# A change to a kernel

A Trainium2 kernel in raw Bass. Each change is traced through the code before it is run; then its result is given, and at the end why.

## The inputs

From the reference program:

~~~python
D_MODEL = 1024
BATCH = 1
SEQ = 512
DEPTH = 2
N_MIXERS = 2
N_POOL_LAYERS = (DEPTH + 1) // 2
N_ATTN_LAYERS = DEPTH // 2
POOL_WINDOWS = (2, 4, 8, 16)
N_POOL_GROUPS = len(POOL_WINDOWS)
POOL_GC = D_MODEL // N_POOL_GROUPS
HEAD_DIM = 64
N_HEADS = D_MODEL // HEAD_DIM
N_KV_HEADS = 4
N_GROUPS = N_HEADS // N_KV_HEADS
WINDOW = 128
BLOCK = 128
QKV_DIM = (N_HEADS + 2 * N_KV_HEADS) * HEAD_DIM
D_FF = 2816
CONV_W = 3
RMS_EPS = 1e-6
DEPTH_2 = 1
N_MIXERS_2 = 4
D_FF_2 = 4 * D_MODEL
CONV_KERNEL = 31
SHORT_CONV = 3
FOX_HEADS = 16
FOX_HEAD_DIM = D_MODEL // FOX_HEADS
Q_BLOCK = 128
GLA_HEADS = 4
GLA_DK = D_MODEL // 2
GLA_DV = D_MODEL
GLA_DK_HEAD = GLA_DK // GLA_HEADS
GLA_DV_HEAD = GLA_DV // GLA_HEADS
GLA_GATE_RANK = 16
GLA_TAU = 16.0
GLA_CHUNK = 64
_drawn_inputs = setup_inputs
def setup_inputs(seed=0):
    out = dict(first_inputs(seed))
    for name, value in second_inputs(seed + 1).items():
        if name != "x":
            out[name + "_2"] = value
    return out
def setup_inputs(seed=0):
    import zlib
    import numpy as np
    out = dict(_drawn_inputs(seed))
    spreads = {}
    factors = {'attn_b_qkv': 3.691,
     'attn_sinks': 3.156,
     'ffn_conv_b': 3.04,
     'a_b_in_2': 4.511,
     'a_ln_b_2': 5.132,
     'a_b_out_2': 3.093}
    for name, (base, spread) in spreads.items():
        noise = np.random.default_rng([zlib.crc32(name.encode()), seed]).standard_normal(out[name].shape)
        drawn = base * np.exp(spread * noise) if base else spread * noise
        out[name] = jnp.asarray(drawn.astype(out[name].dtype))
    for name, factor in factors.items():
        out[name] = (out[name] * factor).astype(out[name].dtype)
    return out
~~~

## The kernel

This version passes the check below. Parts that the changes do not touch are left out, as marked.

~~~python
from contextlib import ExitStack
import numpy as np
import concourse.bass as bass
from concourse import mybir
F32 = mybir.dt.float32
F32R = mybir.dt.float32r
ALU = mybir.AluOpType
ACT = mybir.ActivationFunctionType
AX_X = mybir.AxisListType.X
P = 128
D = 1024
T = 512
C = D // P
NBLK = T // P
EPS = 1e-6
WINDOWS = (2, 4, 8, 16)
PAD = max(WINDOWS)
HEADS, KV, HD = 16, 4, 64
REP = HEADS // KV
FF_PAIRS = 2816 // P
FF_PARTS = (8, 8, 6)
MLP_PARTS = (8, 8, 8, 8)
TAPS = 31
PE_TAPS = (8, 7, 6, 6, 6, 6, 11, 12)
DIAGS = 3
POOL_TAPS = (11, 11, 11, 11, 11, 11, 10, 5)
LATE_TAPS = (4, 5, 6, 6, 6, 6, 1, 0)
PARTS = 6
SLOTS = 4
AHEAD = 3
KT = 8
MASKED = -1.0e30
OVERLAY = 17584
MIX_STEPS = 16
VEC_PARTS = [("pool_b", C), ("pool_scale", C), ("g_mix0", C), ("g_mix1", C), ("g_ffn0", C), ("g_ffn1", C),
             ("g_final", C), ("g_mix2", C), ("g_mlp2", C), ("b_qkv", 12), ("b_in", 2 * C), ("conv_b", C),
             ("ln_g", C), ("ln_b", C), ("b_out", C), ("sinks", HEADS), ("glu", 2 * FF_PAIRS * 8),
             ("conv_w", C * TAPS)]
VEC = {}
_at = 0
for _name, _n in VEC_PARTS:
    VEC[_name] = _at
    _at += _n
VEC_COLS = _at
CST_DIST, CST_INV, CST_ID = 0, 2 * P, 2 * P + PAD
CST_COLS = CST_ID + P
SLOPE = [float(np.float32(2.0 ** (-8.0 / HEADS * (h + 1)))) for h in range(HEADS)]
QKV_ORDER = (8, 10, 0, 1, 2, 3, 9, 11, 4, 5, 6, 7)
FIRST_UNITS = 6
STEPS = [(pr, n, ih) for pr in range(2) for n in range(NBLK) for ih in range(2)]
QKV_SLOT_TILES, WO_SLOT_TILES = 7, 8
WO_SLOT = 7
WO_HALVES = [(kh, th, c) for kh in range(2) for th in range(2) for c in range(C)]
SPLIT_SLOT = {0: (9,), 1: (10,), 2: (11,), 4: (12,), 5: (13,), 6: (14,), 7: (15,), 12: (16,), 13: (17,), 14: (18,), 15: (19,)}
QKV_EVICT_SLOT = {1: 6, 3: 8}
QKV_EVICT_EARLY = {3: 7, 5: 9, 6: 10, 7: 11}
QKV_OUT_SLOT = {2: 6, 3: 7, 4: 8, 5: 9, 6: 10, 7: 11}
V1_SLOT = 4
HALF_SLOT = 16
class Phase:
    def __init__(self, name, weights, units, tiles, unit, chain):
        self.name, self.weights, self.units, self.tiles = name, weights, units, tiles
        self.unit, self.chain = unit, chain
        self.end_chain = chain + (2 * units if name == "pool" else units)
def plan(w):
    phases, unit, chain = {}, 0, 0
    def add(name, weights, units, tiles):
        nonlocal unit, chain
        phases[name] = ph = Phase(name, weights, units, tiles, unit, chain)
        unit, chain = unit + units, ph.end_chain
    def add_mlp(kind, parts, per_part):
        order = [("up", 0)]
        for q in range(1, len(parts)):
            order += [("up", q), ("down", q - 1)]
        order.append(("down", len(parts) - 1))
        for what, q in order:
            if what == "up":
                add(f"{kind}_up{q}", w[f"{kind}_up{q}"], per_part * parts[q], C)
            else:
                add(f"{kind}_down{q}", w[f"{kind}_down{q}"], C, parts[q])
# ... lines 81 to 89 left out
def row(t, c):
    if isinstance(c, int):
        return t[:, c, :]
    return t[:, bass.ds(c, 1), :].rearrange("p o n -> p (o n)")
def col(t, e):
    return t[:, e:e + 1] if isinstance(e, int) else t[:, bass.ds(e, 1)]
def run(eng, step, n, peel_first=False, peel_last=False):
    lo, hi = int(peel_first), n - int(peel_last)
    if peel_first:
        step(0)
    if hi - lo == 1:
        step(lo)
    elif hi > lo:
        with eng.Fori(lo, hi) as i:
            step(i)
    if peel_last:
        step(n - 1)
def build(nc, xT, vec_in, cst_in, w_in, out):
    ph, UNITS, CHAINS = plan(w_in)
    order = list(ph.values())
    with ExitStack() as ctx:
        def sb(name, shape, dt=F32, scope=ctx):
            return scope.enter_context(nc.sbuf_tensor(name, shape, dt))
        def sem(name):
            return ctx.enter_context(nc.semaphore(name))
# ... lines 115 to 130 left out
        with ExitStack() as own:
            ohi = sb("ohi", [P, C, T], F32R, own)
        with ExitStack() as own:
            qkvT = sb("qkvT", [P, 12, T], F32, own)
            olo = sb("olo", [P, C, T], F32R, own)
            vt = sb("vt", [P, NBLK, 2, P], F32, own)
            prob = sb("prob", [P, 3, REP, 2 * P], F32, own)
            pT = sb("pT", [P, 2, 2, REP * P], F32, own)
            stat = sb("stat", [P, 6, NBLK * KV, REP], F32, own)
        with ExitStack() as own:
            ylo = sb("ylo", [P, C, T], F32R, own)
            yhi = sb("yhi", [P, C, T], F32R, own)
        with ExitStack() as own:
            hv = sb("hv", [P, C, T], F32, own)
            hc = sb("hc", [P, 2, TAPS - 1 + T], F32, own)
            dg = sb("dg", [P, DIAGS, max(PE_TAPS) * P], F32, own)
            tapped = sb("tapped", [P, PARTS, T], F32, own)
        sb("overlay", [P, OVERLAY])
        res = sb("res", [P, C, T])
        raw = sb("raw", [P, SLOTS, KT * P])
        vec = sb("vec", [P, VEC_COLS])
        cst = sb("cst", [P, CST_COLS])
        ones = sb("ones", [P, P])
        eps = sb("eps", [P, 5])
        gfm = sb("gfm", [P, C])
        pbs = sb("pbs", [P, C])
        q_scale = sb("q_scale", [P, C])
        r1 = sb("r1", [P, T])
        rms = sb("rms", [P, T])
        rinv = sb("rinv", [P, T])
# ... lines 161 to 163 left out
        tmp = sb("tmp", [P, 4, T])
        gate = sb("gate", [P, 2, T])
        prod = sb("prod", [P, 2, T])
        bank = [ctx.enter_context(nc.psum_tensor(f"bank{b}", [P, T], F32)) for b in range(8)]
        acc = bank[0:4]
# ... lines 169 to 177 left out
        chain_done = sem("chain_done")
        acc_free = sem("acc_free")
# ... lines 180 to 214 left out
        pT_done = sem("pT_done")
        pT_ready = sem("pT_ready")
        pv_done = sem("pv_done")
        p_scaled = sem("p_scaled")
        o_hi = sem("o_hi")
        o_lo = sem("o_lo")
        x2_ready = sem("x2_ready")
        sig_ready = sem("sig_ready")
        hc_ready = sem("hc_ready")
        diag_ready = sem("diag_ready")
        conv_done = sem("conv_done")
        tapped_ready = sem("tapped_ready")
        tapped_steps = sem("tapped_steps")
        tap_steps = sem("tap_steps")
        late_steps = sem("late_steps")
        hv_ready = sem("hv_ready")
        mean_done = sem("mean_done")
        xc_ready = sem("xc_ready")
        xcsq_ready = sem("xcsq_ready")
# ... lines 234 to 241 left out
        ident = cst[:, CST_ID:CST_ID + P]
        def v(name, e=0):
            return col(vec, VEC[name] + e)
        qb, qs = pbs, q_scale
        dist = cst[:, CST_DIST:CST_DIST + 2 * P]
        def o_at(t, s):
            pr, n, ih = STEPS[s]
            return t[:, 4 * pr:4 * pr + 4, n * P:(n + 1) * P].rearrange("p (h i) q -> p h i q", h=2)[:, :, ih, :]
        def wo_unit_end(j):
            return WO_HALVES[j][1] == 1 and WO_HALVES[j][2] % 2 == 1
        def wo_ends(j):
            return sum(wo_unit_end(i) for i in range(j + 1))
        def wait_wo_evicted(eng, j):
            if wo_unit_end(j):
                eng.wait_ge(acc_free, ph["wo"].chain + wo_ends(j))
            else:
                eng.wait_ge(wo_free, j + 1 - wo_ends(j))
        def square_of(c):
            return sq[:, c] if c < 2 else tmp[:, c - 2] if c < 6 else gate[:, c - 6]
        on = slice(PAD, PAD + P + PAD)
        NORMS = ["pool", "ffn0", "qkv", "ffn1", "ain", "mlp"]
        GAIN = {"pool": "g_mix0", "ffn0": "g_ffn0", "qkv": "g_mix1", "ffn1": "g_ffn1", "mlp": "g_mlp2"}
        X = {"ffn0": 0, "qkv": C, "ffn1": 2 * C, "ain": 4 * C, "mlp": 5 * C}
        SS = {"ffn0": 1, "qkv": 10, "ffn1": 19, "ain": 36, "mlp": 36 + 17}
        SQ = {"ffn0": 0, "qkv": 8, "ffn1": 16, "ain": 32, "mlp": 48}
        ND = {"ffn0": 0, "qkv": 1, "ffn1": 2, "ain": 3, "mlp": 5}
        RR = {"pool": 0, "ffn0": 1, "qkv": 2, "ffn1": 3, "ain": 4, "mlp": 7}
        pair0, act0 = {}, {}
        pairs = acts = 0
# ... lines 271 to 278 left out
        def used(unit):
            return 2 * unit + 2 if isinstance(unit, int) and unit < 4 else unit + 5
        def loads(base, i, k):
            return 16 * (i + (base + k) // SLOTS + 1)
        block = ctx.enter_context(nc.Block())
        @block.sync
        def _(sp):
            def load(p, i, k):
                unit = p.unit + SLOTS * i + k
                if isinstance(unit, int) and unit < SLOTS:
                    free, at = None, unit - p.unit
                elif isinstance(i, int):
                    free, at = unit - SLOTS + 1, SLOTS * i + k
                else:
                    free, at = sp.snap(unit - SLOTS + 1), sp.snap(SLOTS * i + k)
                if free is None and k:
                    sp.wait_ge(x_in[k], 16)
                src = p.weights[at] if isinstance(at, int) else \
                    p.weights[bass.ds(at, 1)].rearrange("o p n -> p (o n)")
                if free is not None:
                    sp.wait_ge(lo_done, free)
                sp.dma_start(raw[:, k, 0:p.tiles * P], src).then_inc(w_loaded[k], 16)
            def load_qkv(p, e):
                sp.wait_ge(lo_done, p.unit + e - SLOTS + 1)
                sp.dma_start(raw[:, e % SLOTS, :], p.weights[QKV_ORDER[e]]).then_inc(w_loaded[e % SLOTS], 16)
            def load_wo(p, e):
                kh, c = e // SLOTS, 2 * (e % SLOTS)
                sp.wait_ge(lo_done, p.unit + e - SLOTS + 1)
                sp.dma_start(raw[:, e % SLOTS, :].rearrange("p (c n) -> p c n", c=2),
                             p.weights[c:c + 2, :, 4 * kh * P:4 * (kh + 1) * P].rearrange("c p n -> p c n"))\
                    .then_inc(w_loaded[e % SLOTS], 16)
            for p in order:
                if p.name in ("qkv", "wo"):
                    for e in range(p.units):
                        (load_qkv if p.name == "qkv" else load_wo)(p, e)
                else:
                    run(sp, lambda i: [load(p, i, k) for k in range(SLOTS)], p.units // SLOTS)
            last = ph["mlp_down3"]
            for c in range(C):
                sp.wait_ge(acc_free, last.chain + c + 1)
                sp.dma_start(out[:, c, :], res[:, c, :]).then_inc(stored, 16)
            sp.wait_ge(stored, 16 * C)
        @block.gpsimd
        def _(pool):
            pool.wait_ge(setup, 1)
            pool.wait_ge(cst_loaded, 16)
            nc.gpsimd.tensor_copy(near[:, 0, PAD:PAD + P], ident).then_inc(near_steps, 1)
            for g in range(4):
                pool.wait_ge(near_steps, g + 2)
# ... lines 328 to 330 left out
            def add_squares(name):
                per = 2 if name == "ain" else 1
                for n in range(per * C):
                    which, buf = (n % 2, n % 2) if name == "ain" else (0, n % 2)
                    pool.wait_ge(sq_ready, SQ[name] + n + 1)
                    pool.wait_ge(ssum_ready, SS[name] + n + 1)
                    nc.gpsimd.tensor_tensor(ssum[:, which, :], ssum[:, which, :], sq[:, buf, :], ALU.add)\
                        .then_inc(ssum_ready, 1)
            add_squares("ffn0")
            add_squares("qkv")
            for s in range(len(STEPS)):
# ... lines 342 to 344 left out
                nc.gpsimd.tensor_tensor(a, a, stat[:, 5, s, :].rearrange("p (i o) -> p i o", o=1)
                                        .broadcast_to([P, REP, 2 * P - k0]), ALU.mult).then_inc(p_scaled, 1)
            for m in range(2 * C):
                at = slice(m // C * 2 * P, (m // C + 1) * 2 * P)
# ... lines 349 to 370 left out
        def _(pe):
            def three(out_, hi, lo, mh, ml, first, last):
                nc.tensor.matmul(out_, hi, mh, start=first, stop=False)
                nc.tensor.matmul(out_, hi, ml, start=False, stop=False)
                return nc.tensor.matmul(out_, lo, mh, start=False, stop=last)
            def chain(p, i, k, hi, lo):
                chain_no = p.chain + SLOTS * i + k
                pe.wait_ge(lo_done, p.unit + SLOTS * i + k + 1)
                pe.wait_ge(acc_free, chain_no - 3)
                for t in range(p.tiles):
                    w = slice(t * P, (t + 1) * P)
                    mm = three(acc[k][:], whi[:, k, w], wlo[:, k, w], hi[:, t, :], lo[:, t, :],
                               t == 0, t == p.tiles - 1)
                mm.then_inc(chain_done, 1)
            def first_chains(name, norm_name, n=2):
                p = ph[name]
# ... lines 387 to 400 left out
            def sum_features(name, which=0):
                adds = 17 if name in ("ain", "ffn1") else 9
                pe.wait_ge(ssum_ready, SS[name] + adds)
                if which == 0:
                    pe.wait_ge(rms_ready, RR[name])
                nc.tensor.matmul(norm[which][:], ones[:], ssum[:, which, :], start=True, stop=True)\
                    .then_inc(norm_done, 1)
            def project(name, first, peel_last=False):
                p = ph[name]
                def step(i):
                    peeled = first is not None and isinstance(i, int) and i == 0
                    n = 2 if peeled else 0
                    if peeled:
                        first_chains(name, first, n)
                    for k in range(n, SLOTS):
                        chain(p, i, k, xh, xl)
                run(pe, step, p.units // SLOTS - int(peel_last), peel_first=first is not None)
            def down(name, buf, acts_before):
                p = ph[name]
                pe.wait_ge(act_lo, acts_before + p.tiles)
                run(pe, lambda i: [chain(p, i, k, ahi[:, buf], alo[:, buf]) for k in range(SLOTS)],
                    C // SLOTS)
            def feed_forward(kind, parts):
                for q in range(len(parts)):
                    project(f"{kind}_up{q}", kind if q == 0 else None)
                    if q:
                        down(f"{kind}_down{q - 1}", (q - 1) % 2, act0[f"{kind}_up{q - 1}"])
                q = len(parts) - 1
                down(f"{kind}_down{q}", q % 2, act0[f"{kind}_up{q}"])
# ... lines 430 to 443 left out
            def token_sums(g):
                pe.wait_ge(pair_summed, g + 1)
                for b in range(NBLK):
                    mm = nc.tensor.matmul(norm[0][:, 0:NBLK], square_of(2 * g)[:, b * P:(b + 1) * P], pick[:, b, :],
                                          start=(g == 0 and b == 0), stop=(g == 3 and b == NBLK - 1))
                if g == 3:
                    mm.then_inc(sqsum_done, 1)
# ... lines 451 to 480 left out
            def keys(n):
                return P if n == 0 else 0
# ... lines 483 to 496 left out
            def transposes(s):
                n = STEPS[s][1]
                pe.wait_ge(p_scaled, s + 1)
                if s >= 1:
                    pe.wait_ge(pT_ready, s)
                for b in range(keys(n) // P, 2):
                    for j in range(REP):
                        mm = nc.tensor.transpose(bank[4 + b][:, j * P:(j + 1) * P],
                                                 prob[:, s % 3, j, b * P:(b + 1) * P], ident)
                mm.then_inc(pT_done, 1)
# ... lines 507 to 521 left out
            def value_transposes(pr):
                pe.wait_ge(qkv_ready, 8 if pr else 2)
                if pr:
                    pe.wait_ge(v_ready, 1)
                for n in range(NBLK):
                    mm = nc.tensor.transpose(bank[7][:, n * P:(n + 1) * P],
                                             qkvT[:, 10 + pr, n * P:(n + 1) * P], ident)
                mm.then_inc(vT_done, 1)
            def qkv_tile(x):
                u, t = FIRST_UNITS + x // C, x % C
                k, w = u % SLOTS, slice(t * P, (t + 1) * P)
                if t == 0:
                    pe.wait_ge(lo_done, p.unit + u + 1)
                    pe.wait_ge(acc_free, p.chain + u - 1)
                mm = three(acc[u % 2][:], whi[:, k, w], wlo[:, k, w], xh[:, t, :], xl[:, t, :], t == 0, t == C - 1)
                if t == C - 1:
                    mm.then_inc(chain_done, 1)
            def wo_tile(x):
                j, t = x // 4, x % 4
# ... lines 541 to 546 left out
                if t == 0:
                    pe.wait_ge(lo_done, unit + 1)
                    pe.wait_ge(o_lo, 8 * kh + 4 * th + 4)
                    if j < 2:
                        pe.wait_ge(acc_free, wo.chain - 1 + j)
                    elif last_pass and c in (2, 3):
                        pe.wait_ge(biased, REP * len(STEPS))
                    else:
                        wait_wo_evicted(pe, j - 4 if last_pass and c >= 4 else j - 2)
                mm = three(at[:, 0:2 * P], whi[:, k, w], wlo[:, k, w], ohi[:, 4 * kh + t, tok_],
                           olo[:, 4 * kh + t, tok_], t == 0, t == 3)
                if t == 3:
                    mm.then_inc(chain_done if wo_unit_end(j) else wo_done, 1)
            qkv_left, wo_left = iter(range(8 * (12 - FIRST_UNITS))), iter(range(4 * len(WO_HALVES)))
            def dense(s):
                if s < WO_SLOT:
                    for _, x in zip(range(QKV_SLOT_TILES), qkv_left):
                        qkv_tile(x)
                else:
                    for _ in range(WO_SLOT_TILES):
                        wo_tile(next(wo_left))
# ... lines 568 to 586 left out
                if s:
                    dense(s)
            for x in wo_left:
                wo_tile(x)
            wait_wo_evicted(pe, len(WO_HALVES) - 3)
            feed_forward("ffn1", FF_PARTS)
            p = ph["ain"]
            def convolve(c):
                b = c % 2
                pe.wait_ge(hc_ready, c + 2)
                pe.wait_ge(diag_ready, c + 1)
                if c >= 2:
                    pe.wait_ge(hv_ready, c - 1)
                for k in range(PE_TAPS[c]):
                    w = slice(k * P, (k + 1) * P)
                    mm = nc.tensor.matmul(bank[6 + b][:], dg[:, c % DIAGS, w], hc[:, b, k:k + T],
                                          start=(k == 0), stop=(k == PE_TAPS[c] - 1))
                mm.then_inc(conv_done, 1)
            def feature_sum(c):
                if c == 0:
                    pe.wait_ge(rms_ready, RR["ain"] + 2)
                pe.wait_ge(hv_ready, c + 1)
                mm = nc.tensor.matmul(norm[0][:], ones[:], hv[:, c, :], start=(c == 0), stop=(c == C - 1))
                if c == C - 1:
                    mm.then_inc(mean_done, 1)
            for c in range(C):
# ... lines 613 to 628 left out
            pe.wait_ge(lo_done, p.unit + 2)
            pe.wait_ge(acc_free, p.chain - 2)
            for t in range(C):
                pe.wait_ge(ln_lo, t + 1)
                w = slice(t * P, (t + 1) * P)
                for k in range(2):
                    mm = three(acc[k][:], whi[:, k, w], wlo[:, k, w], yhi[:, t, :], ylo[:, t, :],
                               t == 0, t == C - 1)
                    if t == C - 1:
                        mm.then_inc(chain_done, 1)
            for k in range(2, p.units):
                chain(p, k // SLOTS, k % SLOTS, yhi, ylo)
            feed_forward("mlp", MLP_PARTS)
        @block.scalar
        def _(act):
            def split_hi(base, i, k, tiles=KT):
                if isinstance(i, int) and base + SLOTS * i + k >= UNITS:
                    return
                s, unit = k % SLOTS, base + SLOTS * i + k
                act.wait_ge(w_loaded[s], loads(base, i, k))
                if not (isinstance(unit, int) and unit < SLOTS):
                    act.wait_ge(chain_done, used(unit - SLOTS))
                nc.scalar.activation(whi[:, s, 0:tiles * P], raw[:, s, 0:tiles * P], ACT.Copy)\
                    .then_inc(hi_done, 1)
            def prepare(name, c, buf, reads_done):
# ... lines 654 to 657 left out
                if name in SS:
                    act.wait_ge(ssum_ready, SS[name] + (1 + 2 * c if name == "ain" else c))
                if reads_done:
                    act.wait_ge(chain_done, reads_done)
                nc.scalar.activation(row(xh, c), row(res, c), ACT.Copy, scale=gain).then_inc(xh_ready, 1)
                if name == "ain":
                    nc.scalar.activation(sq[:, 0, :], row(res, c), ACT.Square).then_inc(sq_ready, 1)
# ... lines 665 to 668 left out
            def root(name, which=0):
                act.wait_ge(norm_done, ND[name] + 1)
                nc.scalar.activation(rms[:], norm[which][:], ACT.Sqrt, scale=1.0 / D, bias=eps[:, 0:1])\
                    .then_inc(rms_ready, 1)
            def finish(name, norm_name, reads_done):
                p = ph[name]
                def step(i):
                    for k in range(SLOTS):
                        split_hi(p.unit, i, k + AHEAD)
                        act.wait_ge(acc_free, p.chain + SLOTS * i + k + 1)
                        prepare(norm_name, SLOTS * i + k, k % 2, reads_done)
                run(act, step, C // SLOTS)
            def plain(name, peel_last=False):
                p = ph[name]
                run(act, lambda i: [split_hi(p.unit, i, k + AHEAD) for k in range(SLOTS)], p.units // SLOTS,
                    peel_last=peel_last)
# ... lines 685 to 709 left out
            def mlp_up(name, buf, first, buffer_free):
                p, act_base = ph[name], act0[name]
                def step(i):
                    for k in range(SLOTS):
                        split_hi(p.unit, i, k + AHEAD)
                        if first and isinstance(i, int) and i == 0 and k == 0:
                            root(first)
                        act.wait_ge(prod_ready, act_base + SLOTS * i + k + 1)
                        act.wait_ge(chain_done, buffer_free)
                        nc.scalar.activation(row(ahi[:, buf], SLOTS * i + k), tmp[:, k, :], ACT.Copy)\
                            .then_inc(act_hi, 1)
                run(act, step, p.units // SLOTS, peel_first=bool(first))
# ... lines 722 to 747 left out
            def square(c):
                if c % 2 == 0:
                    act.wait_ge(x_in[c // 2], 16)
                nc.scalar.activation(square_of(c), res[:, c, :], ACT.Square).then_inc(squared, 1)
            def weigh_pooled(g):
                act.wait_ge(w_loaded[g], 16)
                nc.scalar.activation(wg[:, g, 0, :].rearrange("p (o n) -> p o n", o=2),
                                     raw[:, g, 0:4 * P].rearrange("p (o t n) -> p o t n", o=2, t=2)[:, :, 0, :],
                                     ACT.Copy, scale=v("g_mix0", 2 * g)).then_inc(hi_done, 1)
            def bias_residual(c):
                act.wait_ge(chain_done, 2 * (c // 2) + 2)
                nc.scalar.activation(res[:, c, :], res[:, c, :], ACT.Identity, bias=col(pbs, c))\
                    .then_inc(res_biased, 1)
            def weigh_mixed(b):
                nc.scalar.activation(mixed[:, b], mix[:, 1 if b == 0 else 0], ACT.Copy, scale=rinv4[:, b:b + 1])\
                    .then_inc(mixed_act, 1)
# ... lines 764 to 789 left out
            def qkv_out(u):
                m = QKV_ORDER[u]
                act.wait_ge(acc_free, p.chain + u + 1)
                if m < C:
                    act.wait_ge(q_scales, 2)
                    nc.scalar.activation(row(qkvT, m), tmp[:, u % SLOTS, :], ACT.Identity, bias=qb[:, m:m + 1],
                                         scale=qs[:, m:m + 1]).then_inc(qkv_ready, 1)
                else:
                    nc.scalar.activation(row(qkvT, m), tmp[:, u % SLOTS, :], ACT.Identity, bias=v("b_qkv", m))\
                        .then_inc(qkv_ready, 1)
            def copy_v(pr):
                act.wait_ge(vT_done, pr + 1)
                nc.scalar.activation(vt[:, :, pr, :], bank[7][:].rearrange("p (n d) -> p n d", n=NBLK),
                                     ACT.Copy).then_inc(v_ready, 1)
            def exps(s):
                k0 = P if STEPS[s][1] == 0 else 0
                act.wait_ge(max_steps, 2 * (s + 1))
                for i in range(REP):
                    a = prob[:, s % 3, i, k0:2 * P]
                    nc.scalar.activation(a, a, ACT.Exp, bias=stat[:, 1, s, i:i + 1],
                                         accum_out=stat[:, 3, s, i:i + 1])
                nc.scalar.activation(stat[:, 4, s, :], stat[:, 2, s, :], ACT.Exp).then_inc(exp_done, 1)
            def copy_pT(s):
                b0 = 1 if STEPS[s][1] == 0 else 0
                act.wait_ge(pT_done, s + 1)
                if s >= 2:
                    act.wait_ge(pv_done, s - 1)
                for b in range(b0, 2):
                    last = nc.scalar.activation(pT[:, s % 2, b, :], bank[4 + b][:], ACT.Copy)
                last.then_inc(pT_ready, 1)
            def out_hi(s):
                act.wait_ge(pv_done, s + 1)
                nc.scalar.activation(o_at(ohi, s), bank[6][:, 0:2 * P].rearrange("p (j q) -> p j q", j=2), ACT.Copy)\
                    .then_inc(o_hi, 1)
            def prepare_half(m):
                th, c = divmod(m, C)
                at = slice(th * 2 * P, (th + 1) * 2 * P)
                wait_wo_evicted(act, len(WO_HALVES) - 2 * C + m)
                act.wait_ge(ssum_ready, SS["ffn1"] + m)
                act.wait_ge(chain_done, ph["qkv"].end_chain)
                nc.scalar.activation(xh[:, c, at], res[:, c, at], ACT.Copy, scale=v("g_ffn1", c)).then_inc(xh_ready, 1)
                nc.scalar.activation(sq[:, m % 2, at], res[:, c, at], ACT.Square).then_inc(sq_ready, 1)
            last = len(STEPS) - 1
            act.wait_ge(vec_loaded, 16)
# ... lines 834 to 857 left out
            for m in range(2 * (last + 4 - HALF_SLOT), 2 * C):
                if m in (C + 1, C + 3, C + 5):
                    split_hi(wo.unit, 0, C + (m - C) // 2)
                prepare_half(m)
            feed_forward("ffn1", FF_PARTS, 1, "ain")
            p = ph["ain"]
            def diagonals(c):
                if c >= DIAGS:
                    act.wait_ge(conv_done, c - DIAGS + 1)
                for k in range(PE_TAPS[c]):
                    last = nc.scalar.activation(dg[:, c % DIAGS, k * P:(k + 1) * P], ident, ACT.Copy,
                                                scale=v("conv_w", c * TAPS + k))
                last.then_inc(diag_ready, 1)
            def products(c, ks):
                for k in ks:
                    n = sum(POOL_TAPS[:c]) + k
                    if n >= PARTS:
                        m = n - PARTS
                        cm = next(j for j in range(C) if m < sum(POOL_TAPS[:j + 1]))
                        act.wait_ge(tapped_steps, sum(POOL_TAPS[:cm]) - cm + max(m - sum(POOL_TAPS[:cm]), 1))
                    tap = PE_TAPS[c] + k
                    nc.scalar.activation(tapped[:, n % PARTS, :], hc[:, c % 2, tap:tap + T], ACT.Identity,
                                         scale=v("conv_w", c * TAPS + tap),
                                         bias=v("conv_b", c) if k == 0 else 0.0).then_inc(tapped_ready, 1)
            nc.scalar.activation(eps[:, 3:4], eps[:, 0:1], ACT.Sqrt)
            for c in range(C):
                if c < C - 1:
                    split_hi(p.unit, 0, 2 * c + AHEAD)
                if c == 0:
                    act.wait_ge(rinv_ready, 6)
                    nc.scalar.activation(rms[:], rinv[:], ACT.Sqrt, scale=1.0 / D, bias=eps[:, 1:2])\
                        .then_inc(rms_ready, 1)
                    nc.scalar.activation(r1[:], norm[0][:], ACT.Sqrt, scale=1.0 / D, bias=eps[:, 0:1])\
                        .then_inc(rms_ready, 1)
                    diagonals(0)
                act.wait_ge(acc_free, p.chain + 2 * c + 2)
                nc.scalar.activation(gate[:, c % 2, :], tmp[:, 2 * (c % 2) + 1, :], ACT.Sigmoid,
                                     bias=v("b_in", C + c)).then_inc(sig_ready, 1)
                if c < C - 1:
                    split_hi(p.unit, 0, 2 * c + 1 + AHEAD)
                if 1 <= c < C - 1:
                    products(c - 1, range(PARTS, POOL_TAPS[c - 1]))
                act.wait_ge(hc_ready, c + 2)
                if c == C - 1:
                    products(c - 1, range(PARTS, POOL_TAPS[c - 1]))
                products(c, range(min(PARTS, POOL_TAPS[c])))
# ... lines 904 to 913 left out
            act.wait_ge(sqsum_done, 2)
            nc.scalar.activation(rms[:], norm[1][:], ACT.Sqrt, scale=1.0 / D, bias=eps[:, 0:1]).then_inc(rms_ready, 1)
            for c in range(C):
                act.wait_ge(ln_scaled, c + 1)
                nc.scalar.activation(hv[:, c, :], hv[:, c, :], ACT.Silu, scale=v("ln_g", c), bias=v("ln_b", c))\
                    .then_inc(ln_silu, 1)
                act.wait_ge(ln_silu, c + 1)
                nc.scalar.activation(yhi[:, c, :], hv[:, c, :], ACT.Copy).then_inc(ln_hi, 1)
            finish("aout", "mlp", ph["ain"].end_chain)
            feed_forward("mlp", MLP_PARTS, None, None)
        @block.vector
        def _(dve):
            V = nc.vector
            def split_lo(base, i, k, tiles=KT):
                if isinstance(i, int) and base + SLOTS * i + k >= UNITS:
                    return
                s = k % SLOTS
                dve.wait_ge(hi_done, base + SLOTS * i + k + 1)
                V.tensor_tensor(wlo[:, s, 0:tiles * P], raw[:, s, 0:tiles * P],
                                whi[:, s, 0:tiles * P].bitcast(F32), ALU.subtract).then_inc(lo_done, 1)
            def prepare(name, c):
                gain = col(gfm, c) if name == "ain" else v(GAIN[name], c)
                dve.wait_ge(xh_ready, X[name] + c + 1)
                V.scalar_tensor_tensor(row(xl, c), row(res, c), gain, row(xh, c).bitcast(F32),
                                       op0=ALU.mult, op1=ALU.subtract).then_inc(xl_ready, 1)
            def invert(name, k0):
                dve.wait_ge(rms_ready, RR[name] + 1)
                V.reciprocal(rinv[:], rms[:]).then_inc(rinv_ready, 1)
                if name in SS:
                    V.memset(ssum[:], 0.0).then_inc(ssum_ready, 1)
                dve.wait_ge(rinv_ready, k0)
            def add_residual(p, i, k):
                c = SLOTS * i + k
                dve.wait_ge(chain_done, p.chain + c + 1)
                V.tensor_tensor(row(res, c), acc[k][:], row(res, c), ALU.add).then_inc(acc_free, 1)
            def finish(name, norm_name, out_bias=None):
                p = ph[name]
                def step(i):
                    for k in range(SLOTS):
                        c = SLOTS * i + k
                        if out_bias:
                            V.scalar_tensor_tensor(row(res, c), row(res, c), v("g_final", c), r1[:],
                                                   op0=ALU.mult, op1=ALU.mult).then_inc(x2_ready, 1)
                            dve.wait_ge(x2_ready, c + 1)
                            dve.wait_ge(chain_done, p.chain + c + 1)
                            V.scalar_tensor_tensor(row(res, c), acc[k][:], v(out_bias, c), row(res, c),
                                                   op0=ALU.add, op1=ALU.add).then_inc(acc_free, 1)
                        else:
                            add_residual(p, i, k)
# ... lines 963 to 965 left out
            def plain_down(name, peel_last=False):
                p = ph[name]
                def step(i):
                    for k in range(SLOTS):
                        split_lo(p.unit, i, k + AHEAD)
                        add_residual(p, i, k)
                run(dve, step, C // SLOTS, peel_last=peel_last)
# ... lines 973 to 1055 left out
            def weigh_pooled(g):
                dve.wait_ge(hi_done, g + 1)
                V.tensor_scalar(wg[:, g, 1, :].rearrange("p (o n) -> p o n", o=2),
                                raw[:, g, 0:4 * P].rearrange("p (o t n) -> p o t n", o=2, t=2)[:, :, 1, :],
                                v("g_mix0", 2 * g + 1), None, ALU.mult).then_inc(lo_done, 1)
            def pair_squares(g):
                dve.wait_ge(squared, 2 * g + 2)
                V.tensor_tensor(square_of(2 * g), square_of(2 * g), square_of(2 * g + 1), ALU.add)\
                    .then_inc(pair_summed, 1)
            def evict_pooled(n):
                g, h = divmod(n, 2)
                dve.wait_ge(chain_done, n + 1)
                V.tensor_copy(zT[:, g, 2 * h:2 * h + 2, :], acc[n % 4][:].rearrange("p (b d) -> p b d", b=2))\
                    .then_inc(acc_free, 1)
# ... lines 1070 to 1084 left out
            def weigh_mixed(b):
                V.tensor_scalar(mixed[:, b], mix[:, 0], rinv4[:, b:b + 1], None, ALU.mult).then_inc(mixed_dve, 1)
            def add_pooled(c):
                dve.wait_ge(mean_ready, c + 1)
                dve.wait_ge(res_biased, c + 1)
                V.scalar_tensor_tensor(res[:, c, :], bank[4 + c % 4][:], v("pool_scale", c), res[:, c, :],
                                       op0=ALU.mult, op1=ALU.add).then_inc(pooled, 1)
# ... lines 1092 to 1124 left out
            def qkv_evict(u):
                dve.wait_ge(chain_done, p.chain + u + 1)
                if u >= SLOTS:
                    dve.wait_ge(qkv_ready, u - SLOTS + 1)
                V.tensor_tensor(tmp[:, u % SLOTS, :], acc[u % SLOTS if u < FIRST_UNITS else u % 2][:], rinv[:],
                                ALU.mult).then_inc(acc_free, 1)
# ... lines 1131 to 1150 left out
            def denominators(s):
                dve.wait_ge(exp_done, s + 1)
                V.tensor_tensor(stat[:, 4, s, :], stat[:, 3, s, :], stat[:, 4, s, :], ALU.add).then_inc(den_steps, 1)
                dve.wait_ge(den_steps, 2 * s + 1)
                V.reciprocal(stat[:, 5, s, :], stat[:, 4, s, :]).then_inc(den_steps, 1)
            def out_lo(s):
                dve.wait_ge(o_hi, s + 1)
                V.tensor_tensor(o_at(olo, s), bank[6][:, 0:2 * P].rearrange("p (j q) -> p j q", j=2),
                                o_at(ohi, s).bitcast(F32), ALU.subtract).then_inc(o_lo, 1)
            def prepare_half(m):
                th, c = divmod(m, C)
                at = slice(th * 2 * P, (th + 1) * 2 * P)
                dve.wait_ge(xh_ready, X["ffn1"] + m + 1)
                V.scalar_tensor_tensor(xl[:, c, at], res[:, c, at], v("g_ffn1", c), xh[:, c, at].bitcast(F32),
                                       op0=ALU.mult, op1=ALU.subtract).then_inc(xl_ready, 1)
            def wo_add(j):
                kh, th, c = WO_HALVES[j]
                if wo_unit_end(j):
                    dve.wait_ge(chain_done, wo.chain + wo_ends(j))
                else:
                    dve.wait_ge(wo_done, j + 1 - wo_ends(j))
                at = acc[j % 2 + 2 * (kh == 1 and th == 1 and c % 4 >= 2)]
                half = res[:, c, th * 2 * P:(th + 1) * 2 * P]
                V.tensor_tensor(half, at[:, 0:2 * P], half, ALU.add)\
                    .then_inc(acc_free if wo_unit_end(j) else wo_free, 1)
            last = len(STEPS) - 1
            dve.wait_ge(vec_loaded, 16)
# ... lines 1178 to 1214 left out
            p = ph["ain"]
            V.memset(hc[:, :, 0:TAPS - 1], 0.0).then_inc(hc_ready, 1)
            LATE_START = 2
            def own_taps(c):
                return range(PE_TAPS[c] + POOL_TAPS[c], TAPS - LATE_TAPS[c])
            def late_taps(c):
                return range(TAPS - LATE_TAPS[c], TAPS)
            def own_tap(c, n, k):
                x, w = hc[:, c % 2, k:k + T], v("conv_w", c * TAPS + k)
                if n == 0:
                    V.tensor_scalar(taps[:], x, w, None, ALU.mult).then_inc(tap_steps, 1)
                    return
                dve.wait_ge(tap_steps, sum(len(own_taps(j)) for j in range(c)) + n)
                V.scalar_tensor_tensor(hv[:, c, :] if n == len(own_taps(c)) - 1 else taps[:], x, w, taps[:],
                                       op0=ALU.mult, op1=ALU.add).then_inc(tap_steps, 1)
            def late_tap(c, n, k):
                x, w, at = hc[:, c % 2, k:k + T], v("conv_w", c * TAPS + k), bank[6 + c % 2][:]
                if n == 0:
                    dve.wait_ge(conv_done, c + 1)
                else:
                    dve.wait_ge(late_steps, sum(LATE_TAPS[:c]) + c + n)
                V.scalar_tensor_tensor(at, x, w, at, op0=ALU.mult, op1=ALU.add).then_inc(late_steps, 1)
            def collect(c):
                dve.wait_ge(tapped_steps, sum(POOL_TAPS[:c + 1]) - c - 1)
                dve.wait_ge(tap_steps, sum(len(own_taps(j)) for j in range(c + 1)))
                V.tensor_tensor(hv[:, c, :], prod[:, c % 2, :], hv[:, c, :], ALU.add).then_inc(late_steps, 1)
                dve.wait_ge(late_steps, sum(LATE_TAPS[:c + 1]) + c + 1)
                dve.wait_ge(conv_done, c + 1)
                V.tensor_tensor(hv[:, c, :], bank[6 + c % 2][:], hv[:, c, :], ALU.add).then_inc(hv_ready, 1)
            for c in range(C):
                b = c % 2
                if c == 0:
                    split_lo(p.unit, 0, AHEAD)
                    dve.wait_ge(norm_done, ND["ain"] + 2)
                    V.tensor_scalar(rinv[:], norm[0][:], EPS, None, ALU.mult).then_inc(rinv_ready, 1)
                    dve.wait_ge(rinv_ready, 5)
                    V.tensor_tensor(rinv[:], norm[1][:], rinv[:], ALU.add).then_inc(rinv_ready, 1)
                    V.memset(ssum[:], 0.0).then_inc(ssum_ready, 1)
                    dve.wait_ge(rms_ready, RR["ain"] + 1)
                    V.reciprocal(rinv[:], rms[:]).then_inc(rinv_ready, 1)
                    dve.wait_ge(rinv_ready, 7)
                for j in range(2):
                    k = 2 * b + j
                    dve.wait_ge(chain_done, p.chain + 2 * c + j + 1)
                    V.tensor_tensor(tmp[:, k, :], acc[k][:], rinv[:], ALU.mult).then_inc(acc_free, 1)
                if 0 < c < C - 1:
                    split_lo(p.unit, 0, 2 * c + AHEAD)
                dve.wait_ge(sig_ready, c + 1)
                if c >= 2:
                    dve.wait_ge(tapped_ready, sum(POOL_TAPS[:c - 1]))
                    dve.wait_ge(conv_done, c - 1)
                V.scalar_tensor_tensor(hc[:, b, TAPS - 1:TAPS - 1 + T], tmp[:, 2 * b, :], v("b_in", c),
                                       gate[:, b, :], op0=ALU.add, op1=ALU.mult).then_inc(hc_ready, 1)
                dve.wait_ge(hc_ready, c + 2)
                own, late = own_taps(c), late_taps(c - 1) if c else []
                for n in range(max(len(own), len(late) + LATE_START)):
                    if n < len(own):
                        own_tap(c, n, own[n])
                    if n == 2 and c < C - 1:
                        split_lo(p.unit, 0, 2 * c + 1 + AHEAD)
                    if 0 <= n - LATE_START < len(late):
                        late_tap(c - 1, n - LATE_START, late[n - LATE_START])
                if c:
                    collect(c - 1)
            collect(C - 1)
            split_lo(p.unit, 0, 2 * C - 2 + AHEAD)
            dve.wait_ge(mean_done, 1)
            for c in range(C):
                V.scalar_tensor_tensor(hv[:, c, :], norm[0][:], -1.0 / D, hv[:, c, :],
                                       op0=ALU.mult, op1=ALU.add).then_inc(xc_ready, 1)
            for n, (c, e) in enumerate(((4, 5), (6, 7), (4, 6))):
                dve.wait_ge(xcsq_ready, 6 if n == 0 else C)
# ... lines 1287 to 1290 left out
            dve.wait_ge(rms_ready, RR["mlp"])
            V.reciprocal(rinv[:], rms[:]).then_inc(rinv_ready, 1)
            dve.wait_ge(rinv_ready, 8)
            for c in range(C):
                V.tensor_tensor(hv[:, c, :], hv[:, c, :], rinv[:], ALU.mult).then_inc(ln_scaled, 1)
                if c >= 2:
                    dve.wait_ge(ln_hi, c - 1)
# ... lines 1298 to 1307 left out
def _units(w):
    k, n = w.shape
    return np.ascontiguousarray(w.reshape(k // P, P, n // P, P).transpose(2, 1, 0, 3).reshape(n // P, P, k))
def _cols(v_):
    return v_.reshape(-1, P).T
def kernel(**inputs):
# ... lines 1314 to 1321 left out
        at = 0
# ... lines 1323 to 1328 left out
    def by_head(t):
        return t.reshape(t.shape[:-1] + (HEADS, HD))[..., heads, :].reshape(t.shape)
# ... lines 1331 to 1336 left out
    at = 0
# ... lines 1338 to 1361 left out
    aps = {k: nc.dram_tensor(k, t.shape, F32, kind="ExternalInput").ap() for k, t in arrays.items()}
    out = nc.dram_tensor("outT", (P, C, T), F32, kind="ExternalOutput").ap()
# ... lines 1364 to 1368 left out
~~~

## The check

Each version is built for the chip and then run in the instruction-level simulator with its race detector on. The run must end, and the outputs must be finite and agree with the reference within bounds. A version can fail by a data race, a semaphore race, a deadlock, NaN or inf, wrong values, a read of memory that it has not written, or a refusal by the build. The simulator fills memory that was never written with NaN and refuses most reads of bytes that still belong to an earlier tile.

## Change 1, to the kernel above

~~~diff
--- before.py
+++ after.py
@@ -21,10 +21,13 @@
 FF_PARTS = (8, 8, 6)
 MLP_PARTS = (8, 8, 8, 8)
 TAPS = 31
-PE_TAPS = (8, 7, 6, 6, 6, 6, 11, 12)
+PE_TAPS = (10, 8, 8, 8, 8, 8, 14, 12)
+SHIFTS = 2
+GROUP = P // SHIFTS
+GATE_AT = 5
 DIAGS = 3
 POOL_TAPS = (11, 11, 11, 11, 11, 11, 10, 5)
-LATE_TAPS = (4, 5, 6, 6, 6, 6, 1, 0)
+LATE_TAPS = (4, 5, 6, 6, 6, 6, 0, 0)
 PARTS = 6
 SLOTS = 4
 AHEAD = 3
@@ -137,14 +140,17 @@
             prob = sb("prob", [P, 3, REP, 2 * P], F32, own)
             pT = sb("pT", [P, 2, 2, REP * P], F32, own)
             stat = sb("stat", [P, 6, NBLK * KV, REP], F32, own)
+            pair_w = sb("pair_w", [P, SHIFTS, C * TAPS], F32, own)
+            pair_id = sb("pair_id", [P, GROUP], F32, own)
         with ExitStack() as own:
             ylo = sb("ylo", [P, C, T], F32R, own)
             yhi = sb("yhi", [P, C, T], F32R, own)
         with ExitStack() as own:
             hv = sb("hv", [P, C, T], F32, own)
             hc = sb("hc", [P, 2, TAPS - 1 + T], F32, own)
-            dg = sb("dg", [P, DIAGS, max(PE_TAPS) * P], F32, own)
+            dg = sb("dg", [P, DIAGS, max(PE_TAPS) // SHIFTS, SHIFTS, GROUP], F32, own)
             tapped = sb("tapped", [P, PARTS, T], F32, own)
+            shifted = sb("shifted", [P, 2, SHIFTS, max(PE_TAPS) - SHIFTS + T], F32, own)
         sb("overlay", [P, OVERLAY])
         res = sb("res", [P, C, T])
         raw = sb("raw", [P, SLOTS, KT * P])
@@ -221,6 +227,8 @@
         x2_ready = sem("x2_ready")
         sig_ready = sem("sig_ready")
         hc_ready = sem("hc_ready")
+        hc_shifted = sem("hc_shifted")
+        pairs_loaded = sem("pairs_loaded")
         diag_ready = sem("diag_ready")
         conv_done = sem("conv_done")
         tapped_ready = sem("tapped_ready")
@@ -293,6 +301,8 @@
                     free, at = sp.snap(unit - SLOTS + 1), sp.snap(SLOTS * i + k)
                 if free is None and k:
                     sp.wait_ge(x_in[k], 16)
+                if p.name == "ain":
+                    at = at ^ 1
                 src = p.weights[at] if isinstance(at, int) else \
                     p.weights[bass.ds(at, 1)].rearrange("o p n -> p (o n)")
                 if free is not None:
@@ -307,11 +317,41 @@
                 sp.dma_start(raw[:, e % SLOTS, :].rearrange("p (c n) -> p c n", c=2),
                              p.weights[c:c + 2, :, 4 * kh * P:4 * (kh + 1) * P].rearrange("c p n -> p c n"))\
                     .then_inc(w_loaded[e % SLOTS], 16)
+            def load_pairs():
+                w, i = VEC["conv_w"], CST_ID
+                for s in range(SHIFTS):
+                    rows = slice(s * GROUP, (s + 1) * GROUP)
+                    sp.dma_start(pair_id[rows, :], cst_in[0:GROUP, i:i + GROUP]).then_inc(pairs_loaded, 16)
+                    for g in range(SHIFTS):
+                        n = C * TAPS - s
+                        sp.dma_start(pair_w[rows, g, 0:n], vec_in[g * GROUP:(g + 1) * GROUP, w + s:w + s + n])\
+                            .then_inc(pairs_loaded, 16)
+            def shift_hc(c):
+                n = PE_TAPS[c] - SHIFTS + T
+                sp.wait_ge(hc_ready, c + 2)
+                if c >= 2:
+                    sp.wait_ge(conv_done, c - 1)
+                for g in range(SHIFTS):
+                    for s in range(SHIFTS):
+                        sp.dma_start(shifted[s * GROUP:(s + 1) * GROUP, c % 2, g, 0:n],
+                                     hc[g * GROUP:(g + 1) * GROUP, c % 2, s:s + n]).then_inc(hc_shifted, 16)
+            def load_conv_stage():
+                ain, aout = ph["ain"], ph["aout"]
+                shifts = {min(2 * c + KT - 1, 2 * C + SLOTS): c for c in range(C)}
+                for n in range(ain.units + aout.units):
+                    p, e = (ain, n) if n < ain.units else (aout, n - ain.units)
+                    load(p, e // SLOTS, e % SLOTS)
+                    if n in shifts:
+                        shift_hc(shifts[n])
             for p in order:
                 if p.name in ("qkv", "wo"):
+                    if p.name == "qkv":
+                        load_pairs()
                     for e in range(p.units):
                         (load_qkv if p.name == "qkv" else load_wo)(p, e)
-                else:
+                elif p.name == "ain":
+                    load_conv_stage()
+                elif p.name != "aout":
                     run(sp, lambda i: [load(p, i, k) for k in range(SLOTS)], p.units // SLOTS)
             last = ph["mlp_down3"]
             for c in range(C):
@@ -593,14 +633,16 @@
             p = ph["ain"]
             def convolve(c):
                 b = c % 2
-                pe.wait_ge(hc_ready, c + 2)
+                pe.wait_ge(hc_shifted, 16 * SHIFTS * SHIFTS * (c + 1))
                 pe.wait_ge(diag_ready, c + 1)
                 if c >= 2:
                     pe.wait_ge(hv_ready, c - 1)
-                for k in range(PE_TAPS[c]):
-                    w = slice(k * P, (k + 1) * P)
-                    mm = nc.tensor.matmul(bank[6 + b][:], dg[:, c % DIAGS, w], hc[:, b, k:k + T],
-                                          start=(k == 0), stop=(k == PE_TAPS[c] - 1))
+                pairs = PE_TAPS[c] // SHIFTS
+                for q in range(pairs):
+                    for g in range(SHIFTS):
+                        mm = nc.tensor.matmul(bank[6 + b][g * GROUP:(g + 1) * GROUP, :], dg[:, c % DIAGS, q, g, :],
+                                              shifted[:, b, g, SHIFTS * q:SHIFTS * q + T],
+                                              start=(q == 0), stop=(q == pairs - 1))
                 mm.then_inc(conv_done, 1)
             def feature_sum(c):
                 if c == 0:
@@ -864,9 +906,13 @@
             def diagonals(c):
                 if c >= DIAGS:
                     act.wait_ge(conv_done, c - DIAGS + 1)
-                for k in range(PE_TAPS[c]):
-                    last = nc.scalar.activation(dg[:, c % DIAGS, k * P:(k + 1) * P], ident, ACT.Copy,
-                                                scale=v("conv_w", c * TAPS + k))
+                if c == 0:
+                    act.wait_ge(pairs_loaded, 16 * SHIFTS * (SHIFTS + 1))
+                for q in range(PE_TAPS[c] // SHIFTS):
+                    e = c * TAPS + SHIFTS * q
+                    for g in range(SHIFTS):
+                        last = nc.scalar.activation(dg[:, c % DIAGS, q, g, :], pair_id[:], ACT.Copy,
+                                                    scale=pair_w[:, g, e:e + 1])
                 last.then_inc(diag_ready, 1)
             def products(c, ks):
                 for k in ks:
@@ -890,8 +936,8 @@
                     nc.scalar.activation(r1[:], norm[0][:], ACT.Sqrt, scale=1.0 / D, bias=eps[:, 0:1])\
                         .then_inc(rms_ready, 1)
                     diagonals(0)
-                act.wait_ge(acc_free, p.chain + 2 * c + 2)
-                nc.scalar.activation(gate[:, c % 2, :], tmp[:, 2 * (c % 2) + 1, :], ACT.Sigmoid,
+                act.wait_ge(acc_free, p.chain + 2 * c + 1)
+                nc.scalar.activation(gate[:, c % 2, :], tmp[:, 2 * (c % 2), :], ACT.Sigmoid,
                                      bias=v("b_in", C + c)).then_inc(sig_ready, 1)
                 if c < C - 1:
                     split_hi(p.unit, 0, 2 * c + 1 + AHEAD)
@@ -1241,6 +1287,10 @@
                 dve.wait_ge(late_steps, sum(LATE_TAPS[:c + 1]) + c + 1)
                 dve.wait_ge(conv_done, c + 1)
                 V.tensor_tensor(hv[:, c, :], bank[6 + c % 2][:], hv[:, c, :], ALU.add).then_inc(hv_ready, 1)
+            def evict(c, j):
+                k = 2 * (c % 2) + j
+                dve.wait_ge(chain_done, p.chain + 2 * c + j + 1)
+                V.tensor_tensor(tmp[:, k, :], acc[k][:], rinv[:], ALU.mult).then_inc(acc_free, 1)
             for c in range(C):
                 b = c % 2
                 if c == 0:
@@ -1253,17 +1303,16 @@
                     dve.wait_ge(rms_ready, RR["ain"] + 1)
                     V.reciprocal(rinv[:], rms[:]).then_inc(rinv_ready, 1)
                     dve.wait_ge(rinv_ready, 7)
-                for j in range(2):
-                    k = 2 * b + j
-                    dve.wait_ge(chain_done, p.chain + 2 * c + j + 1)
-                    V.tensor_tensor(tmp[:, k, :], acc[k][:], rinv[:], ALU.mult).then_inc(acc_free, 1)
+                    evict(0, 0)
+                evict(c, 1)
                 if 0 < c < C - 1:
                     split_lo(p.unit, 0, 2 * c + AHEAD)
                 dve.wait_ge(sig_ready, c + 1)
+                dve.wait_ge(acc_free, p.chain + 2 * c + 2)
                 if c >= 2:
                     dve.wait_ge(tapped_ready, sum(POOL_TAPS[:c - 1]))
                     dve.wait_ge(conv_done, c - 1)
-                V.scalar_tensor_tensor(hc[:, b, TAPS - 1:TAPS - 1 + T], tmp[:, 2 * b, :], v("b_in", c),
+                V.scalar_tensor_tensor(hc[:, b, TAPS - 1:TAPS - 1 + T], tmp[:, 2 * b + 1, :], v("b_in", c),
                                        gate[:, b, :], op0=ALU.add, op1=ALU.mult).then_inc(hc_ready, 1)
                 dve.wait_ge(hc_ready, c + 2)
                 own, late = own_taps(c), late_taps(c - 1) if c else []
@@ -1272,6 +1321,8 @@
                         own_tap(c, n, own[n])
                     if n == 2 and c < C - 1:
                         split_lo(p.unit, 0, 2 * c + 1 + AHEAD)
+                    if n == GATE_AT and c < C - 1:
+                        evict(c + 1, 0)
                     if 0 <= n - LATE_START < len(late):
                         late_tap(c - 1, n - LATE_START, late[n - LATE_START])
                 if c:
~~~

### Trace

1. Hunks in order.
 - Constants: `PE_TAPS` all even, `LATE_TAPS[6]` 1 to 0, new `SHIFTS`, `GROUP`, `GATE_AT`.
 - Buffers: `pair_w`, `pair_id`, `shifted` new; `dg` reshaped.
 - Semaphores `hc_shifted`, `pairs_loaded`.
 - sync `load`: `at ^ 1` for ain.
 - sync: `load_pairs`, `shift_hc`, `load_conv_stage`; phase loop rerouted.
 - PE `convolve`: two 64-column matmuls per tap pair into banks 6 and 7.
 - scalar `diagonals` and the sigmoid's wait and slot.
 - vector: `evict`, slot swap, early eviction at n = 5.

2. Tap counts. Own taps are 31 - LATE - PE - POOL: c=0 gives 6, c=1 gives 7, c=2..5 give 6, c=6 gives 31-0-14-10 = 7, c=7 gives 14. Does n = 5 always occur for c < 7? Loop lengths are 6, 7, 7, 8, 8, 8, 8. It does, so every `evict(c + 1, 0)` is traced. With no late taps at c=6, `collect(6)` waits for `sum(LATE_TAPS[:7]) + 7`, its own increment; the counts agree.

3. Space. Attention scope in floats: 6144+4096+1024+3072+2048+384 = 16768, plus 496 and 64 = 17328, below 17584. That leaves 256 floats, 1024 bytes. Conv scope: 4096+1084+2688+3072+2096 = 13036. `pair_w` starts at 16768, above the conv scope, so conv writes do not touch it. Whether another overlay scope reaches 16768 between qkv and ain lies in left-out lines.

4. `load_pairs`. `pair_w[s*64+r, g, e]` receives vec column conv_w+s+e of channel g*64+r. With s=1, n = 247, ending exactly at VEC_COLS. The unwritten column 247 is not read: the largest e is 217+10 = 227. Six DMAs give 96, and `act.wait_ge(pairs_loaded, 16 * SHIFTS * (SHIFTS + 1))` is 96, the full total, so no partial count can satisfy it.

5. Arithmetic. `dg` row s*64+r, column m holds w[g*64+r, 2q+s] where r = m. `shifted` row s*64+r at 2q+t holds hc[g*64+r, 2q+s+t]. The product sums taps 2q and 2q+1 for output channel g*64+m. Taps 0 to PE-1 are covered since every count is even. Read end is 2q+T = PE-2+512 = n; for c=6 that is 524, the allocated width. The largest source column is 525 of 542.

6. PSUM. Do the two `start=(q == 0)` groups in one bank clear each other? Outputs are partitions 0-63 and 64-127, distinct quadrants. The Trainium skill's PSUM page says `first_mm` clears only the bank over the quadrants written, and groups in different quadrants are independent. The operands are SBUF fp32, K=128, output start 64, which are legal. Vector access to the bank stays behind `conv_done`, and reuse behind `hv_ready`.

7. Gate and value swap. `at ^ 1` makes chain 2c the gate and 2c+1 the value. Sigmoid reads `tmp[2b]` after `acc_free >= chain+2c+1`; the value read of `tmp[2b+1]` waits for +2. Early `evict(c+1, 0)` overwrites the slot sigmoid c-1 read; vector has already waited for `sig_ready, c + 1`. `evict(c, 1)` overwrites what hc(c-2) read, and `hc_ready, c` was waited. Evictions remain in chain order, so `acc_free` thresholds hold.

8. Could the early eviction deadlock? It needs chain 2c+2 before `collect(c-1)`. That fails if PE puts `feature_sum(c-1)` before that chain. The PE loop is left out, so this stays unproven.

9. sync order. Shift c follows load 2c+7, whose `lo_done` needs unit 2c+3, split at vector trip c before hc(c). For c=0: load 7 needs unit 3, split at the start. For c=3: load 13 needs unit 9, split in trip 3. Shift 7 follows load 20, needing unit 16, split in trip 6; load 21 needs unit 17, split after `collect(7)`. The `min` puts shift 7 ahead of that load, so no cycle here.

10. Buffer reuse. `shift_hc(c)` waits `conv_done, c - 1`, so convolve(c-2) has left `shifted[c % 2]`. Vector overwrites `hc[b]` only after `conv_done, c - 1`, and convolve(c-2) waited for its shift. Both are ordered if the `hc_shifted` wait means what it says.

11. Does it? `pe.wait_ge(hc_shifted, 16 * SHIFTS * SHIFTS * (c + 1))` waits for 64 at c=0. Shift 0 issues four DMAs of 16; shift 1 issues four more on the same semaphore. What keeps shift 1 from issuing while shift 0 is in flight? `shift_hc(1)` waits only `hc_ready, 3`; its conv wait begins at c=2. The loads before it, n=8 and 9, wait `lo_done` for units up to 5.

12. Following `hc_ready` 3 back: hc(1) on vector follows `evict(1, 1)` (chain 3), `sig_ready` 2, and own taps of trip 0. None of these waits for `conv_done` 1 or `hc_shifted`; the first use of `conv_done` 1 is `late_tap(0, ...)`, after hc(1). On scalar, `split_hi` waits on `chain_done`, and `diagonals` waits on `conv_done` only from c=3. The remaining link would be PE placing convolve(0) ahead of chain 3, in the left-out loop. Running chains one trip ahead is compatible with the printed waits and gives no such link.

13. Middle trip c=4: shift 4 waits `conv_done, 3`, so convolve(2) is finished. Shift 3 is not covered, since hc(4) precedes `late_tap(3)`. PE's wait for 64*4 = 256 could then be met by some increments of shift 4 while a share of shift 3 is missing. The last trip, c=7, has no later shift.

14. Can queue order close it? The skill's DMA page says completion is not FIFO per issuing engine, and that two DMAs in flight sharing a semaphore can fill each other's count, advising one semaphore per in-flight slot. The old code keeps one per slot (`w_loaded[k]`), with each reload behind `lo_done`. `hc_shifted` has one semaphore for two slots.

15. Weighing. Arithmetic, extents, PSUM groups and slot swaps close on printed lines. The fault that remains is the shared `hc_shifted`: the wait at 64 can be met by increments of shift 1 unless the unseen PE order prevents it. Simulated timing separates the shifts by a trip of vector work, so values would probably be right, but the ordering is missing. A semaphore race is the likeliest first report; a deadlock from step 8 ranks lower.

Verdict before the run: it fails with a semaphore race (chance of passing: 40 in 100).

### Result

The version failed with a semaphore race.

~~~text
SemaphoreRace: SP (I-689) increments semaphore 159:hc_shifted from 64 to 80 and is not ordered after PE (I-4678)'s wait for it >= 64, which can be met by SP (I-680) (incremented it to 16), SP (I-681) (incremented it to 32), SP (I-682) (incremented it to 48), SP (I-683) (incremented it to 64) and also by SP (I-681) (incremented it to 32), SP (I-682) (incremented it to 48), SP (I-683) (incremented it to 64) and this update: on hardware the wait may pass after either.
~~~

## Trying a fix

Step 11 found this fault. SP I-680 to I-683 are shift 0's four increments of `hc_shifted`; I-689, from 64 to 80, is shift 1's first. PE I-4678 is `convolve(0)`'s wait for 64. A repair needs one semaphore per `shifted` slot, since `conv_done` already orders its reuse.

~~~diff
--- before.py
+++ after.py
@@ -228,5 +228,5 @@
         sig_ready = sem("sig_ready")
         hc_ready = sem("hc_ready")
-        hc_shifted = sem("hc_shifted")
+        hc_shifted = [sem(f"hc_shifted{b}") for b in range(2)]
         pairs_loaded = sem("pairs_loaded")
         diag_ready = sem("diag_ready")
@@ -335,5 +335,5 @@
                     for s in range(SHIFTS):
                         sp.dma_start(shifted[s * GROUP:(s + 1) * GROUP, c % 2, g, 0:n],
-                                     hc[g * GROUP:(g + 1) * GROUP, c % 2, s:s + n]).then_inc(hc_shifted, 16)
+                                     hc[g * GROUP:(g + 1) * GROUP, c % 2, s:s + n]).then_inc(hc_shifted[c % 2], 16)
             def load_conv_stage():
                 ain, aout = ph["ain"], ph["aout"]
@@ -634,5 +634,5 @@
             def convolve(c):
                 b = c % 2
-                pe.wait_ge(hc_shifted, 16 * SHIFTS * SHIFTS * (c + 1))
+                pe.wait_ge(hc_shifted[b], 16 * SHIFTS * SHIFTS * (c // 2 + 1))
                 pe.wait_ge(diag_ready, c + 1)
                 if c >= 2:
~~~

Each slot gains 64 per shift, so trips 0 and 1 wait for 64 and trips 6 and 7 for 256. Shift c + 2 waits for `conv_done` c + 1, which follows `convolve(c)` and its wait, so every later increment is ordered. One more semaphore is needed. A fault in the left-out overlay scopes or PE loop could still show, but no wait is added that could deadlock. Chance of passing: 85 in 100.

The patched version passed the check.

The run confirms the forecast, though the patched version was not run on a chip. The patch cures the fault: no wait is added, and shift c + 1 may still overlap shift c. The cause's "A repair needs one semaphore per `shifted` slot" is too strong: an added wait for `conv_done` before each next shift would also order the increments, at the price of that overlap; whether the left-out PE loop would let that version end is not shown. The printed code shows no other place to mend: `pairs_loaded` is awaited once, at its full total.

## Why change 1 failed

The deciding rule is in the Trainium skill's DMA page: DMA completion is not FIFO per issuing engine, and two DMAs in flight on one semaphore can fill each other's count. Before the change `convolve` read `hc` itself behind `hc_ready`, which vector instructions raise, so no DMA stood between. A chip could give wrong values: `convolve(0)` could read part of `shifted[:, 0]` before it lands. No chip run shows this.

The trace in hindsight. The trace's forecast was right, by the right cause. Steps 11 to 14 decided it, and they hold. Step 13 was right to extend the doubt to shifts 3 and 4, which no run shows separately. Step 12's remaining link and step 8 rested on the left-out PE loop; the result shows that the loop does not order shift 1 after `convolve(0)`'s wait. Step 3's doubt about other overlay scopes and step 8's deadlock are closed for the simulator by the patched version, which keeps those lines.

To carry over. When new DMAs fill alternating slots and signal one semaphore, check that the next slot's first increment is ordered after the consumer's wait for the previous slot, or after all the increments which that wait counts; if it is ordered after neither, add such an order or give each slot its own semaphore, with each slot's reuse ordered.
